# A change to a kernel

A Trainium2 kernel in Tile for eight cores. Each change is traced through the code before it is run; then its result is given, and at the end why.

## The inputs

From the reference program:

~~~python
D_MODEL = 1024
BATCH = 1
SEQ = 256
DEPTH = 2
CTX_LEN = 256
GRID_W = 64
ROPE_BASE = 10000.0
NORM_EPS = 1e-6
LN_EPS = 1e-5
NEG_INF = -1e30
N_MOD = 9
FFN_RES = 0.5
D_FF = 2816
A_HEADS = 8
A_KV_HEADS = 2
A_HEAD_DIM = 64
A_WINDOW = 128
A_BLOCK = 128
B_CH = 512
B_KERNEL = 31
A_Q_W = A_HEADS * A_HEAD_DIM
A_KV_W = A_KV_HEADS * A_HEAD_DIM
AB_IN_W = A_Q_W + 2 * A_KV_W + 2 * B_CH
AB_OUT_W = A_Q_W + B_CH
C_HEADS = 8
C_Q_LORA = 256
C_KV_LORA = 256
C_NOPE = 128
C_ROPE = 64
C_V = 128
C_BLOCK = 128
kernel_name = "hybrid_prefix_dit_macaron_block"
_drawn_inputs = setup_float32
def setup_float32(seed: int = 0) -> dict:
    key = jax.random.key(0)
    ks = jax.random.split(key, 32)
    f32 = jnp.float32
    n_even = (DEPTH + 1) // 2
    n_odd = DEPTH // 2
    def w(k, shape, fan_in, gain=1.0):
        return jax.random.normal(k, shape, f32) * (gain * fan_in ** -0.5)
    def ones_noise(k, shape):
        return 1.0 + 0.02 * jax.random.normal(k, shape, f32)
    def small(k, shape):
        return 0.02 * jax.random.normal(k, shape, f32)
    return {
        "x": jax.random.normal(ks[0], (BATCH, SEQ, D_MODEL), f32),
        "c": jax.random.normal(ks[1], (BATCH, D_MODEL), f32),
        "ctx": jax.random.normal(ks[2], (BATCH, CTX_LEN, D_MODEL), f32),
        "c_ctx": jax.random.normal(ks[3], (D_MODEL,), f32),
        "w_mod": w(ks[4], (DEPTH, D_MODEL, N_MOD * D_MODEL), D_MODEL, 0.5),
        "b_mod": small(ks[5], (DEPTH, N_MOD * D_MODEL)),
        "g_norm": ones_noise(ks[6], (DEPTH, 3, D_MODEL)),
        "ffn_w_in": w(ks[7], (DEPTH, 2, D_MODEL, 2 * D_FF), D_MODEL),
        "ffn_w_out": w(ks[8], (DEPTH, 2, D_FF, D_MODEL), D_FF),
        "ab_w_in": w(ks[9], (n_even, D_MODEL, AB_IN_W), D_MODEL),
        "a_sink": 0.5 * jax.random.normal(ks[10], (n_even, A_HEADS), f32),
        "b_w_dw": w(ks[11], (n_even, B_KERNEL, B_CH), B_KERNEL),
        "b_b_dw": small(ks[12], (n_even, B_CH)),
        "b_ln_g": ones_noise(ks[13], (n_even, B_CH)),
        "b_ln_b": small(ks[14], (n_even, B_CH)),
        "ab_w_out": w(ks[15], (n_even, AB_OUT_W, D_MODEL), AB_OUT_W),
        "c_w_dq": w(ks[16], (n_odd, D_MODEL, C_Q_LORA), D_MODEL),
        "c_g_q": ones_noise(ks[17], (n_odd, C_Q_LORA)),
        "c_w_uq": w(ks[18], (n_odd, C_Q_LORA, C_HEADS * (C_NOPE + C_ROPE)), C_Q_LORA),
        "c_w_dkv": w(ks[19], (n_odd, D_MODEL, C_KV_LORA + C_ROPE), D_MODEL),
        "c_g_kv": ones_noise(ks[20], (n_odd, C_KV_LORA)),
        "c_w_uk": w(ks[21], (n_odd, C_KV_LORA, C_HEADS * C_NOPE), C_KV_LORA),
        "c_w_uv": w(ks[22], (n_odd, C_KV_LORA, C_HEADS * C_V), C_KV_LORA),
        "c_w_o": w(ks[23], (n_odd, C_HEADS * C_V, D_MODEL), C_HEADS * C_V),
        "g_final": ones_noise(ks[24], (D_MODEL,)),
    }
def setup_float32(seed=0):
    import zlib
    import numpy as np
    out = dict(_drawn_inputs(seed))
    spreads = {}
    factors = {'b_mod': 2.697,
     'g_norm': 8.0,
     'a_sink': 8.0,
     'b_b_dw': 28.725,
     'b_ln_g': 37.213,
     'b_ln_b': 41.964,
     'c_g_q': 8.0,
     'c_g_kv': 22.354,
     'g_final': 23.341}
    for name, (base, spread) in spreads.items():
        noise = np.random.default_rng([zlib.crc32(name.encode()), seed]).standard_normal(out[name].shape)
        drawn = base * np.exp(spread * noise) if base else spread * noise
        out[name] = __import__('jax').numpy.asarray(drawn.astype(out[name].dtype))
    for name, factor in factors.items():
        out[name] = (out[name] * factor).astype(out[name].dtype)
    return out
def setup_inputs():
    return {k: jnp.asarray(v).astype(jnp.bfloat16) for k, v in setup_float32(0).items()}
~~~

## The kernel

This version passes the check below. Parts that the changes do not touch are left out, as marked.

~~~python
from contextlib import ExitStack
import ml_dtypes
import numpy as np
import concourse.bass as bass
from concourse import mybir
BF = mybir.dt.bfloat16
F16 = mybir.dt.float16
F32 = mybir.dt.float32
ALU = mybir.AluOpType
ACT = mybir.ActivationFunctionType
AX = mybir.AxisListType
GROUPS = [list(range(8))]
SHARD = ("core_a", "core_b", "hbm")
FF = 352
FFC = [(0, 128), (128, 128), (256, 96)]
ACTS = 0.125
def input_shard_spec():
    return {
        "ffn_w_out": (None, None, SHARD, None),
        "a_sink": (None, SHARD),
        "b_w_dw": (None, None, SHARD),
        "b_b_dw": (None, SHARD),
# ... lines 23 to 29 left out
def rope_np():
    t = np.arange(256)
    inv = 10000.0 ** (-np.arange(0, 32, 2, dtype=np.float32) / 32)
    ar = (t // 64).astype(np.float32)[:, None] * inv
    ac = (t % 64).astype(np.float32)[:, None] * inv
    ang = np.concatenate([ar, ar, ac, ac], axis=-1).astype(np.float32)
    return np.cos(ang).astype(np.float32), np.sin(ang).astype(np.float32)
def rot_np(n):
    m = np.zeros((n, n), np.float32)
    for b in range(0, n, 32):
        for i in range(16):
            m[b + 16 + i, b + i] = -1.0
            m[b + i, b + 16 + i] = 1.0
    return m
class Clock:
    def __init__(self):
        self.free = {e: 0.0 for e in ("T", "V", "A", "P", "D")}
        self.writes, self.reads, self.slots, self.born = {}, {}, {}, {}
    @staticmethod
    def span(ap):
        (pitch, _), *rest = ap.ap
        off = ap.offset % pitch if isinstance(ap.offset, int) and pitch else 0
        return off, off + sum((n - 1) * abs(st) for st, n in rest) + 1
    def ready(self, ap, eng):
        lo, hi = self.span(ap)
        t = self.born.get(ap.name, 0.0)
        for a, b, f, e in self.writes.get(ap.name, ()):
            if a < hi and lo < b:
                hop = 0 if e == eng == "T" else 125 if e == eng else 200 if e == "T" else 0 if e == "D" else 150
                t = max(t, f + hop)
        return t
    def run(self, eng, cost, outs, ins):
        t = self.free[eng]
        for ap in ins:
            t = max(t, self.ready(ap, eng))
        for ap in list(outs) + list(ins):
            if str(ap.space).startswith("PS"):
# ... lines 67 to 70 left out
        end = t + cost
        self.free[eng] = end
        for ap in outs:
            lo, hi = self.span(ap)
# ... lines 75 to 80 left out
    def arrive(self, ap, t):
        lo, hi = self.span(ap)
        self.writes.setdefault(ap.name, []).append((lo, hi, t, "D"))
    def bank(self, tag, n, name):
        q = self.slots.setdefault(tag, [])
        if len(q) >= n:
            old = q[-n]
            t = max([f for _, _, f, _ in self.writes.get(old, ())] + list(self.reads.get(old, {}).values()) + [0.0])
            self.born[name] = t + 150
        q.append(name)
class Timed:
    def __init__(self, eng, key, clock, last):
        self.eng, self.key, self.clock, self.last = eng, key, clock, last
    def __getattr__(self, op):
        f = getattr(self.eng, op)
        def call(*args, **kw):
            i = f(*args, **kw)
            aps = [a for a in list(args) + list(kw.values()) if hasattr(a, "ap") and hasattr(a, "space")]
            outs, ins = aps[:1], aps[1:]
            if "accum_out" in kw:
                outs.append(kw["accum_out"])
                ins = [a for a in ins if a is not kw["accum_out"]]
            n = 1
            for d in (ins[0] if op.startswith("reduce") else outs[0]).shape[1:]:
                n *= d
            psum = any(str(a.space).startswith("PS") for a in outs + ins)
            wide = any("32" in str(a.dtype) for a in aps)
            ptr = sum(1 for a in ins if len(a.shape) == 2 and a.shape[1] == 1 and n > 1)
            if self.key == "T":
                cost = max(25, n * 0.512) * (4 if "32" in str(ins[0].dtype) else 1)
                if outs[0].shape[0] == 32 and n >= 64 and outs[0].ap[0][1] == 32 and ins[0].shape[0] == 128:
                    cost /= 4
            elif self.key == "V":
                cost = 65 + n * (1.04 if wide or psum else 0.52) + 50 * (ptr > 0)
            elif self.key == "A":
                cost = (50 if psum else 95) + n * 0.83 + 93 * ptr
            elif kw.get("op") == ALU.pow:
                cost = 345 + 160 * n
            else:
                cost = 100 + n * (0.6 if op == "memset" else 1.75)
            end = self.clock.run(self.key, cost, outs, ins)
            if self.key in "VA":
                self.last["gate"] = (getattr(i, "inst", getattr(i, "ins", i)), end)
            return i
        return call
def kernel(tc, ins, outs):
    nc = tc.nc
    st = ExitStack()
    wp = st.enter_context(tc.sbuf_pool(name="wp", bufs=1))
    sb = st.enter_context(tc.sbuf_pool(name="sb", bufs=1))
    ps = st.enter_context(tc.psum_pool(name="ps", bufs=1))
    clk = Clock()
    last = {}
    V, A, P, T = (Timed(e, k, clk, last) for e, k in ((nc.vector, "V"), (nc.scalar, "A"), (nc.gpsimd, "P"), (nc.tensor, "T")))
    def bank(tag, dt=F32):
        n = {"w": 4, "ms": 3, "fill": 1}[tag]
        t = ps.tile([128, 512 if dt == F32 else 1024], dt, name="b_" + tag, tag=tag, bufs=n)
        clk.bank(tag, n, t[:].name)
        return t
    pid = nc.sync.partition_id()
    loaded = [1200.0]
    def dma(out, in_, eng=None, small=False):
        i = (eng or nc.sync).dma_start(out=out, in_=in_)
        if out.name in tiles:
            n = 1
            for d in out.shape:
                n *= d
            run = out.ap[-1][1] * (4 if "32" in str(out.dtype) else 2)
            loaded[0] += max(10 if small else 50, n * (4 if "32" in str(out.dtype) else 2) / (350 if run >= 512 else 180))
            clk.arrive(out, loaded[0] + 1900)
        return i
    class Known:
        def __contains__(self, name):
            return True
    tiles = Known()
    cosn, sinn = rope_np()
    ident_d = nc.inline_tensor(np.eye(128, dtype=np.float32).astype(ml_dtypes.bfloat16), "c_ident")
    perm_d = nc.inline_tensor(rot_np(128).astype(ml_dtypes.bfloat16), "c_perm")
    cs_d = nc.inline_tensor(
        np.stack([np.tile(cosn.T, (2, 1)), np.tile(sinn.T, (2, 1))], 1).astype(np.float32), "c_cs")
    csr_d = nc.inline_tensor(np.stack([cosn, sinn], 1).astype(np.float32), "c_csr")
    q = np.arange(256)
    mk = np.where(np.abs(q[:, None] - q[None, :]) <= 128, 0.0, -1e30).astype(ml_dtypes.bfloat16)
    mask_d = nc.inline_tensor(mk, "c_mask")
    pending, arrived = [], set()
    def after(inst, earlier, why):
        tc.add_manual_dep(inst, earlier, mybir.DependencyInfo(mybir.DependencyClass.Sync, mybir.DependencyReason.DATA),
                          reason=why)
    def raw(i):
        return getattr(i, "inst", getattr(i, "ins", i))
    def load(out, in_, key):
        pending.append((key, out, in_))
    def issue(gate=None):
        key, out, in_ = pending.pop(0)
        t = loaded[0]
        i = raw(dma(out=out, in_=in_))
        if gate is not None:
            after(i, gate.name, "load pacing")
        if all(k != key for k, _, _ in pending):
            arrived.add(key)
        return loaded[0] - t
    def need(key):
        while key not in arrived:
            issue()
    def adma(out, in_):
        return dma(out, in_, nc.scalar, small=True)
    cc16 = wp.tile([16, 128], BF, name="cc16")
    adma(out=cc16[0:8], in_=ins["c"][0].rearrange("(k p) -> k p", p=128))
    adma(out=cc16[8:16], in_=ins["c_ctx"][:].rearrange("(k p) -> k p", p=128))
    xin = {}
    for s in ("h", "x"):
        xin[s] = sb.tile([128, 2, 1024], BF, name="xin_" + s, tag="yb_" + s)
    def load_xin(s, a):
        src = ins["ctx" if s == "h" else "x"][0].rearrange("(a p) d -> p a d", p=128)
        dma(out=xin[s][:, a], in_=src[:, a])
    load_xin("h", 0)
    load_xin("h", 1)
    ident = wp.tile([128, 128], BF, name="ident")
    adma(out=ident[:], in_=ident_d[:])
    wm = ins["w_mod"]
    wm0a = wp.tile([128, 8, 256], BF, name="wm0a")
    dma(out=wm0a[:], in_=wm[0].rearrange("(k p) n -> p k n", p=128)[:, :, bass.ds(pid * 256, 256)])
    bm0 = wp.tile([1, 256], BF, name="bm0")
    dma(out=bm0[:], in_=ins["b_mod"][0:1, bass.ds(pid * 256, 256)])
    sma = wp.tile([48, 128], BF, name="sma")
    adma(out=sma[:], in_=ins["g_norm"][:].rearrange("l n (c p) -> (l n c) p", p=128))
    wi, wo = {}, {}
    def alloc_ffn(l, j):
        wi[l, j] = wp.tile([128, 8, 2, FF], BF, name=f"wi{l}{j}", tag="wi00" if l + j in (0, 2) else f"wi{l}{j}")
        wo[l, j] = wp.tile([128, 3, 1024], BF, name=f"wo{l}{j}", tag="wo00" if l + j in (0, 2) else f"wo{l}{j}")
    def load_ffn_in(l, j):
        src = ins["ffn_w_in"][l, j].rearrange("(k p) (g n) -> p k g n", p=128, g=2)
        for g in range(2):
            for k in range(0, 8, 4):
                load(wi[l, j][:, k:k + 4, g], src[:, k:k + 4, g, bass.ds(pid * FF, FF)], ("wi", l, j))
    def load_ffn_out(l, j):
        src = ins["ffn_w_out"][l, j]
        load(wo[l, j][:, 0:2], src[0:256].rearrange("(k p) n -> p k n", p=128), ("wo", l, j))
        load(wo[l, j][0:96, 2], src[256:352], ("wo", l, j))
    alloc_ffn(0, 0)
    load_ffn_in(0, 0)
# ... lines 222 to 226 left out
    wm0b = wp.tile([128, 8, 896], BF, name="wm0b", tag="big")
    srcm = wm[0].rearrange("(k p) n -> p k n", p=128)
    for k in range(0, 8, 2):
        load(wm0b[:, k:k + 2], srcm[:, k:k + 2, bass.ds(pid * 896 + 2048, 896)], "wm0b")
    bm0b = wp.tile([1, 896], BF, name="bm0b")
    load(bm0b[:], ins["b_mod"][0:1, bass.ds(pid * 896 + 2048, 896)], "wm0b")
    xown = {}
    for s, nm in (("h", "ctx"), ("x", "x")):
        xown[s] = wp.tile([32, 1024], BF, name="xown_" + s)
        load(xown[s][:], ins[nm][0, bass.ds(pid * 32, 32), :], "xown")
    smb = wp.tile([128, 128], BF, name="smb")
    P.memset(smb[:], 0.0)
    load(smb[0:8], ins["g_final"][:].rearrange("(c p) -> c p", p=128), "smb")
    load(smb[8:10], ins["c_g_kv"][0].rearrange("(c p) -> c p", p=128), "smb")
    load(smb[10:12], ins["c_g_q"][0].rearrange("(c p) -> c p", p=128), "smb")
    load(smb[64:95, 0:64], ins["b_w_dw"][0], "smb")
    load(smb[95:96, 0:64], ins["b_ln_g"][:], "smb")
    load(smb[96:97, 0:64], ins["b_ln_b"][:], "smb")
    sink = wp.tile([128, 1], BF, name="sink")
    load(sink[:], ins["a_sink"][:].broadcast_to([128, 1]), "smb")
    bdw = wp.tile([1, 64], BF, name="bdw")
    load(bdw[:], ins["b_b_dw"][:], "smb")
    perm = wp.tile([128, 128], BF, name="perm")
    load(perm[:], perm_d[:], "wab")
    wab = wp.tile([128, 8, 320], BF, name="wab")
    srcab = ins["ab_w_in"][0].rearrange("(k p) n -> p k n", p=128)
    kv = pid // 4
    for i, off in enumerate((pid * 64, kv * 64 + 512, pid * 64 + 768, pid * 64 + 1280, kv * 64 + 640)):
        load(wab[:, :, i * 64:(i + 1) * 64], srcab[:, :, bass.ds(off, 64)], "wab")
    cs = wp.tile([128, 2, 256], F32, name="cs")
    load(cs[:], cs_d[:], "wab")
    mask = wp.tile([128, 2, 256], BF, name="mask")
    load(mask[:], mask_d[:].rearrange("(a p) k -> p a k", p=128), "wab")
    csr = wp.tile([32, 2, 64], F32, name="csr")
    load(csr[:], csr_d[bass.ds(pid * 32, 32)], "wab")
    wabo = wp.tile([128, 1024], BF, name="wabo")
    load(wabo[0:64], ins["ab_w_out"][0, bass.ds(pid * 64, 64), :], "wabo")
    load(wabo[64:128], ins["ab_w_out"][0, bass.ds(pid * 64 + 512, 64), :], "wabo")
    alloc_ffn(0, 1)
    load_ffn_in(0, 1)
    load_ffn_out(0, 1)
    wm1 = wp.tile([128, 8, 1152], BF, name="wm1")
    srcm1 = wm[1].rearrange("(k p) n -> p k n", p=128)
    for k in range(8):
        load(wm1[:, k], srcm1[:, k, bass.ds(pid * 1152, 1152)], "wm1")
    bm1 = wp.tile([1, 1152], BF, name="bm1")
    load(bm1[:], ins["b_mod"][1:2, bass.ds(pid * 1152, 1152)], "wm1")
    alloc_ffn(1, 0)
    load_ffn_in(1, 0)
    load_ffn_out(1, 0)
    wdd = wp.tile([128, 8, 576], BF, name="wdd")
# ... lines 278 to 280 left out
    wuq = wp.tile([128, 2, 192], BF, name="wuq")
    load(wuq[:], ins["c_w_uq"][0].rearrange("(k p) n -> p k n", p=128), "wu")
    wuk = wp.tile([128, 2, 128], BF, name="wuk")
    load(wuk[:], ins["c_w_uk"][0].rearrange("(k p) n -> p k n", p=128), "wu")
    wuv = wp.tile([128, 2, 128], BF, name="wuv")
    load(wuv[:], ins["c_w_uv"][0].rearrange("(k p) n -> p k n", p=128), "wu")
    wco = wp.tile([128, 1024], BF, name="wco")
    load(wco[:], ins["c_w_o"][0], "wco")
    st.enter_context(tc.manual_schedule(engines={mybir.EngineType.PE, mybir.EngineType.Activation, mybir.EngineType.DVE}))
    id16 = wp.tile([128, 128], F16, name="id16")
    V.tensor_copy(id16[:], ident[:])
    idf = wp.tile([32, 32], F32, name="idf")
    V.tensor_copy(idf[:], ident[0:32, 0:32])
    onesb = wp.tile([128, 1], BF, name="onesb")
    P.memset(onesb[:], 1.0)
    mhalf = wp.tile([128, 4], F32, name="mhalf")
    P.memset(mhalf[:], -0.5)
    onerow = wp.tile([1, 128], BF, name="onerow")
    P.memset(onerow[:], 1.0)
    brow = wp.tile([1, 4], BF, name="brow")
    P.memset(brow[:], 0.0)
    P.memset(brow[:, 0:2], 1.0)
    def tanh_half(out, in_):
        A.activation(out, in_, ACT.Tanh, scale=0.5)
    cps = bank("ms", BF)
    T.transpose(cps[:, 0:16], cc16[:], ident[0:16, 0:16])
    cth = wp.tile([128, 16], F32, name="cth")
    tanh_half(cth[:], cps[:, 0:16])
    csl = wp.tile([128, 16], F32, name="csl")
    V.scalar_tensor_tensor(csl[:], cth[:], 1.0, cps[:, 0:16], op0=ALU.add, op1=ALU.mult)
    V.tensor_scalar(csl[:], csl[:], 0.5, None, op0=ALU.mult)
    cst = wp.tile([128, 8, 4], F16, name="cst")
    csv = csl[:].rearrange("p (s k) -> p k s", s=2)
    V.tensor_copy(cst[:, :, 0:2], csv)
    V.tensor_tensor(cst[:, :, 2:4], csv, cst[:, :, 0:2], op=ALU.subtract)
    def collective(dst, src, stream, repeat=None, rearrange=None):
        with tc.collective(replica_groups=GROUPS, shared_outs=[dst], sems=1, stream=stream) as cc:
            (recv,) = cc.sems
            inc = cc.remote_dma_broadcast_einops(dst, src, remote_sem=recv, repeat=repeat, rearrange=rearrange)
            cc.wait_inc(recv, inc, acquire=[dst])
        n = 1
        for d in src.shape:
            n *= d
        n *= (4 if "32" in str(src.dtype) else 2) * (8 if repeat else 1)
        clk.arrive(dst, max(clk.ready(src, "D"), clk.free["P"]) + 570 + max(100, n / 360) + 570)
    me = {}
    def mod_piece(wt, bt, ncol, name, then=None):
        nb = ncol // 128
        tp = bank("ms")
        for b in range(nb):
            o = tp[:, 4 * b:4 * b + 4]
            for k in range(8):
                T.matmul(o, lhsT=wt[:, k, 128 * b:128 * b + 128], rhs=cst[:, k], start=(k == 0), stop=False)
            T.matmul(o, lhsT=bt[:, 128 * b:128 * b + 128], rhs=brow[:], start=False, stop=True)
            yield
        tv = tp[:, 0:4 * nb].rearrange("p (b s) -> p b s", s=4)
        mhi = sb.tile([128, nb, 2], F32, name="mh_" + name)
        V.tensor_copy(mhi[:], tv[:, :, 0:2])
        mine = sb.tile([128, nb, 2], F32, name="mm_" + name)
        V.tensor_tensor(mine[:], mhi[:], tv[:, :, 2:4], op=ALU.add)
        every = wp.tile([128, 8, 2 * nb], F32, name="me_" + name)
        collective(every[:], mine[:].rearrange("p b s -> p (b s)"), "m", repeat="R p f -> S p R f")
        me[name] = every[:].rearrange("p r (b s) -> p (r b) s", s=2)
        if then is not None:
            then()
        yield C, every[:]
    smt = wp.tile([128, 48], F32, name="smt")
    smtb = wp.tile([128, 128], F32, name="smtb")
    def gcol(l, n):
        return smt[:, (l * 3 + n) * 8:(l * 3 + n) * 8 + 8]
    SI = {"x": 0, "h": 1}
    Am, Bm = {}, {}
    def set_mods(l, n, shift, scale):
        t = wp.tile([128, 8, 2], F32, name=f"A{l}{n}")
        V.scalar_tensor_tensor(t[:], scale, 1.0, gcol(l, n).unsqueeze(2).broadcast_to([128, 8, 2]),
                               op0=ALU.add, op1=ALU.mult)
        Am[l, n] = t
        Bm[l, n] = shift
    gates = {}
    def set_gate(l, n, ap, mult):
        t = wp.tile([128, 8, 2], F32, name=f"G{l}{n}")
        V.tensor_scalar(t[:], ap, mult, None, op0=ALU.mult)
        gates[l, n] = t
    C = "chain"
# ... lines 365 to 367 left out
    def first_norm(s):
        ss = wp.tile([128, 2], F32, name="ss0_" + s)
        ms = wp.tile([128, 2], F32, name="ms0_" + s)
        rs = wp.tile([128, 2], F32, name="rs0_" + s)
        dg = sb.tile([128, 2, 128], F16, name="dg0", bufs=2)
        for a in range(2):
            junk = sb.tile([128, 1024], BF, name="junk")
# ... lines 375 to 377 left out
        for a in range(2):
            V.tensor_scalar(dg[:, a], id16[:], rs[:, a:a + 1], None, op0=ALU.mult)
        yield C, dg[:], xin[s][:]
        xm = sb.tile([128, 8, 256], F16, name="xm0_" + s, tag="a2_" + s)
        xm0[s] = xm
        tps = []
        def evac():
            c0, tp = tps.pop(0)
            for c in (c0, c0 + 1):
                sc, bi = Am[0, 0][:, c, SI[s]:SI[s] + 1], Bm[0, 0][:, c, SI[s]:SI[s] + 1]
                src = tp[:, (c - c0) * 256:(c - c0) * 256 + 256]
                if c0 % 4:
                    A.activation(xm[:, c], src, ACT.Identity, scale=sc, bias=bi)
                else:
                    V.tensor_scalar(xm[:, c], src, sc, bi, op0=ALU.mult, op1=ALU.add)
        if s == "x":
            yield "wait", ("A", 0, 0)
        for c0 in range(0, 8, 2):
            if len(tps) == 3 or (s == "x" and len(tps) == 1):
                yield "wait", ("A", 0, 0)
                evac()
            tp = bank("w")
            for c in (c0, c0 + 1):
                for a in range(2):
                    o = (c - c0) * 256 + a * 128
                    T.matmul(tp[:, o:o + 128], lhsT=xin[s][:, a, c * 128:c * 128 + 128], rhs=dg[:, a],
                             start=True, stop=True)
            tps.append((c0, tp))
            yield
        while tps:
            evac()
    xhi, xlo = {}, {}
    def residual(s):
        tp = bank("ms", BF)
        for c in range(8):
            T.transpose(tp[:, c * 32:c * 32 + 32], xown[s][:, c * 128:c * 128 + 128], ident[0:32, 0:32])
        xhi[s] = wp.tile([128, 256], BF, name="xhi_" + s)
        xlo[s] = wp.tile([128, 256], F16, name="xlo_" + s)
        V.tensor_copy(xhi[s][:], tp[:, 0:256])
    def evac_y(pb, d, half, ybuf, gate, eng):
        src = pb[:, half * 256:half * 256 + 256].rearrange("p (S t) -> p S t", t=32)
        if eng:
            A.activation(ybuf[:, :, d], src, ACT.Copy, scale=1.0 if gate is None else gate[:, d])
        elif gate is None:
            V.tensor_copy(ybuf[:, :, d], src)
        else:
            V.tensor_scalar(ybuf[:, :, d], src, gate[:, d], None, op0=ALU.mult)
    def ffn(s, l, j, rhs, gate):
        yield "load", ("wi", l, j)
        yield "load", ("wo", l, j)
        w, w2 = wi[l, j], wo[l, j]
        act = sb.tile([128, 3, 256], F16, name="act_" + s)
        for c, (o, m) in enumerate(FFC):
# ... lines 431 to 439 left out
            th = sb.tile([128, 256], F32, name="th", bufs=2)
            tanh_half(th[0:m], pb[0:m, 0:256])
            sg = sb.tile([128, 256], F32, name="sg", bufs=2)
# ... lines 443 to 445 left out
        ybuf = sb.tile([128, 8, 8, 32], F16, name="yb_" + s, tag="yb_" + s)
        def mm(pb, d, c, first, last):
            m = FFC[c][1]
            T.matmul(pb[:, (d % 2) * 256:(d % 2) * 256 + 256], lhsT=w2[0:m, c, d * 128:d * 128 + 128],
                     rhs=act[0:m, c], start=first, stop=last)
        pbs = [bank("w"), bank("w")]
        for i in range(2):
            for e in range(2):
                for c in range(2):
                    mm(pbs[i], 2 * i + e, c, c + e == 0, False)
        yield C, act[:, 2]
        for i in range(2):
            for e in range(2):
                mm(pbs[i], 2 * i + e, 2, False, e == 1)
            for e in range(2):
                evac_y(pbs[i], 2 * i + e, e, ybuf, gate, i == 0)
        yield
        for ds, eng in (((4, 5), 1), ((6,), 0), ((7,), 1)):
            pb = bank("w")
            for d in ds:
                for c in range(3):
                    mm(pb, d, c, c == 0, c == 2)
            for d in ds:
                evac_y(pb, d, d % 2, ybuf, gate, eng)
            yield
        return ybuf
    def reduce_add(s, ybuf, gate=None):
        a2 = sb.tile([128, 8, 256], F16, name="a2_" + s, tag="a2_" + s)
        collective(a2[:], ybuf[:].rearrange("p S d t -> p S (d t)"), "a" + s, rearrange="R p S f -> S p R f")
        yield C, a2[:]
        rd = bank("ms")
        if gate is None:
            T.matmul(rd[:, 0:256], lhsT=ident[:], rhs=xhi[s][:], start=True, stop=False)
            T.matmul(rd[:, 0:256], lhsT=id16[:], rhs=xlo[s][:], start=False, stop=False)
        else:
            yield "wait", gate
        for r in range(8):
            T.matmul(rd[:, 0:256], lhsT=id16[:], rhs=a2[:, r], start=(gate is not None and r == 0), stop=(r == 7))
        if gate is None:
            return rd[:, 0:256].rearrange("p (c t) -> p c t", t=32)
        xg = sb.tile([128, 8, 32], F32, name="xgt")
        V.tensor_tensor(xg[:], rd[:, 0:256].rearrange("p (c t) -> p c t", t=32),
                        gate_of(*gate[1:], s).broadcast_to([128, 8, 32]), op=ALU.mult)
        V.tensor_tensor(xg[:], xg[:], xhi[s][:].rearrange("p (c t) -> p c t", t=32), op=ALU.add)
        return xg[:]
    def norm(s, xr, Amod, Bmod, out):
        sq = sb.tile([128, 8, 32], BF, name="sq_" + s)
        A.activation(sq[:], xr, ACT.Square)
        xa = sb.tile([128, 8, 32], F32, name="xa_" + s)
        V.tensor_tensor(xa[:], xr, Amod.broadcast_to([128, 8, 32]), op=ALU.mult)
        yield C, sq[:]
        sp = bank("ms")
        for c in range(8):
            T.matmul(sp[0:32, 0:1], lhsT=sq[:, c], rhs=onesb[:], start=(c == 0), stop=(c == 7))
        ms = sb.tile([32, 1], F32, name="ms_" + s)
        V.tensor_scalar(ms[:], sp[0:32, 0:1], 1.0 / 1024, 1e-6, op0=ALU.mult, op1=ALU.add)
        rs = sb.tile([32, 1], F32, name="rs_" + s)
        P.tensor_tensor(rs[:], ms[:], mhalf[0:32, 0:1], op=ALU.pow)
        if Bmod is not None:
            hi = xhi[s][:].rearrange("p (c t) -> p c t", t=32)
            A.copy(hi, xr)
            V.tensor_tensor(xlo[s][:].rearrange("p (c t) -> p c t", t=32), xr, hi, op=ALU.subtract)
        yield C, rs[:]
        rb = bank("ms")
        T.matmul(rb[:, 0:32], lhsT=rs[:].broadcast_to([32, 128]), rhs=idf[:], start=True, stop=True)
        rbb = rb[:, 0:32].unsqueeze(1).broadcast_to([128, 8, 32])
        if Bmod is None:
            V.tensor_tensor(out, xa[:], rbb, op=ALU.mult)
            return
        xb = sb.tile([128, 8, 32], F32, name="xb_" + s)
        V.tensor_tensor(xb[:], xa[:], rbb, op=ALU.mult)
        V.tensor_tensor(out, xb[:], Bmod.broadcast_to([128, 8, 32]), op=ALU.add)
    def norm_own(s, xr, l, n):
        xo = sb.tile([128, 8, 32], F16, name="xo_" + s)
        i = SI[s]
        yield "wait", ("A", l, n)
        yield from norm(s, xr, Am[l, n][:, :, i:i + 1], Bm[l, n][:, :, i:i + 1], xo[:])
        return xo
    def norm_gather(s, xr, l, n):
        xo = yield from norm_own(s, xr, l, n)
        g = sb.tile([128, 8, 256], F16, name="xg_" + s, tag="xg_" + s)
        collective(g[:], xo[:].rearrange("p c t -> p (c t)"), "g" + s, repeat="R p f -> S p R f")
        yield C, g[:]
        stage[s] += 1
        gv = g[:].rearrange("p r (c t) -> p r c t", t=32)
        return lambda k: gv[:, :, k, :]
    def gate_of(l, n, s):
        return gates[l, n][:, :, SI[s]:SI[s] + 1]
    wtap = wp.tile([128, 16], F32, name="wtap")
    dtap = wp.tile([128, 16, 64], BF, name="dtap")
    id2 = wp.tile([128, 64], BF, name="id2")
    lngb = wp.tile([64, 2], F32, name="lngb")
    sinkf = wp.tile([128, 2], F32, name="sinkf")
    def conv_consts():
        P.memset(wtap[:], 0.0)
        V.tensor_scalar(wtap[0:64, :], smtb[0:64, 64:96:2], 0.5, None, op0=ALU.mult)
        V.tensor_scalar(wtap[64:128, 0:15], smtb[64:128, 65:95:2], 0.5, None, op0=ALU.mult)
        V.tensor_copy(id2[0:64], ident[0:64, 0:64])
        V.tensor_copy(id2[64:128], ident[64:128, 64:128])
        P.tensor_tensor(dtap[:], id2[:].unsqueeze(1).broadcast_to([128, 16, 64]),
                        wtap[:].unsqueeze(2).broadcast_to([128, 16, 64]), op=ALU.mult)
        V.tensor_scalar(lngb[:], smtb[0:64, 95:97], 0.5, None, op0=ALU.mult)
        V.tensor_copy(sinkf[:, 0:1], sink[:])
        V.tensor_scalar(sinkf[:, 1:2], sinkf[:, 0:1], -1.0, None, op0=ALU.mult)
    kT = wp.tile([64, 512], F16, name="kT")
    vA = wp.tile([128, 4, 64], F16, name="vA")
    qTs = {}
    def ab_in(s, rhs):
# ... lines 554 to 559 left out
        qT = wp.tile([64, 256], F16, name="qT_" + s)
        qTs[s] = qT
        if s == "x":
            qk = sb.tile([128, 256], F16, name="qk16")
            A.copy(qk[:], pq[:, 0:256])
            t1 = sb.tile([128, 256], F32, name="rt1")
# ... lines 566 to 577 left out
        if s == "x":
            yield C, qk[:]
            pr = bank("ms")
            T.matmul(pr[:, 0:256], lhsT=perm[:], rhs=qk[:], start=True, stop=True)
            t2 = sb.tile([128, 256], F32, name="rt2")
            V.tensor_tensor(t2[:], pr[:, 0:256], cs[:, 1], op=ALU.mult)
# ... lines 584 to 587 left out
    def conv(s, rhs, cat):
# ... lines 589 to 593 left out
        sgm = sb.tile([64, 256], F32, name="sgm")
        tanh_half(sgm[:], pa[64:128, 0:256])
        y2 = wp.tile([128, 286], F16, name="y2_" + s)
# ... lines 597 to 601 left out
        for a in range(2):
            for j in range(16):
                T.matmul(pc[:, a * 64:a * 64 + 64], lhsT=y2[:, a * 128 + 2 * j:a * 128 + 2 * j + 128],
                         rhs=dtap[:, j], start=(j == 0), stop=False)
            T.matmul(pc[:, a * 64:a * 64 + 64], lhsT=onerow[:], rhs=bdw[:], start=False, stop=True)
        yc = sb.tile([128, 2, 64], F32, name="yc_" + s)
        stt = sb.tile([128, 4], F32, name="stt_" + s)
        A.copy(yc[:], pc[:, 0:128].rearrange("p (a d) -> p a d", a=2))
        V.reduce_sum(stt[:, 0:2], yc[:], axis=AX.X)
        for a in range(2):
            junk = sb.tile([128, 64], F32, name="junk2")
            A.activation(junk[:], yc[:, a], ACT.Square, accum_out=stt[:, 2 + a:3 + a])
        sta = sb.tile([128, 8, 4], F32, name="sta_" + s)
        collective(sta[:], stt[:], "c" + s, repeat="R p f -> S p R f")
        yield C, sta[:]
        sm4 = sb.tile([128, 4], F32, name="sm4_" + s)
        V.reduce_sum(sm4[:], sta[:].rearrange("p r f -> p f r"), axis=AX.X)
        mu = sb.tile([128, 4], F32, name="mu_" + s)
        V.tensor_scalar(mu[:], sm4[:], 1.0 / 512, None, op0=ALU.mult)
        m2 = sb.tile([128, 2], F32, name="m2_" + s)
# ... lines 622 to 624 left out
        rs = sb.tile([128, 2], F32, name="rsc_" + s)
        P.tensor_tensor(rs[:], m2[:], mhalf[:, 0:2], op=ALU.pow)
        yield "sleep", rs[:]
        z = sb.tile([128, 2, 64], F16, name="z_" + s)
# ... lines 629 to 632 left out
        for a in range(2):
            T.matmul(pz[0:64, a * 128:a * 128 + 128], lhsT=z[:, a], rhs=id16[:], start=True, stop=True)
        zz = sb.tile([64, 256], F32, name="zz")
        V.tensor_scalar(zz[:], pz[0:64, 0:256], lngb[:, 0:1], lngb[:, 1:2], op0=ALU.mult, op1=ALU.add)
        th = sb.tile([64, 256], F32, name="zth")
# ... lines 638 to 640 left out
    def soft1(S, nk, scale, sinkcol):
        rm = sb.tile([128, 1], F32, name="rm", bufs=2)
        V.reduce_max(rm[:], S[:, 0:nk], axis=AX.X)
        nm = sb.tile([128, 1], F32, name="nm", bufs=2)
        if sinkcol is not None:
            V.tensor_scalar(nm[:], rm[:], -scale, sinkcol[:, 1:2], op0=ALU.mult, op1=ALU.min)
        else:
            V.tensor_scalar(nm[:], rm[:], -scale, None, op0=ALU.mult)
        Pm = sb.tile([128, 512], F16, name="Pm", bufs=2)
        den = sb.tile([128, 1], F32, name="den", bufs=2)
        if sinkcol is not None:
            es = sb.tile([128, 1], F32, name="es", bufs=2)
            A.activation(es[:], sinkcol[:, 0:1], ACT.Exp, bias=nm[:, 0:1])
        A.activation(Pm[:, 0:nk], S[:, 0:nk], ACT.Exp, scale=scale, bias=nm[:, 0:1], accum_out=den[:])
        return Pm, den, (es if sinkcol is not None else None)
    def soft2(Pm, den, es):
        if es is not None:
            V.tensor_tensor(den[:], den[:], es[:], op=ALU.add)
        ri = sb.tile([128, 1], F32, name="ri", bufs=2)
        V.reciprocal(ri[:], den[:])
        dg = sb.tile([128, 128], F16, name="dga", bufs=2)
        V.tensor_scalar(dg[:], id16[:], ri[:, 0:1], None, op0=ALU.mult)
        return dg
    def attention(s, scores, nk, scale, vtile, vc, vd, cat, sinkcol, middle=None):
        sf = []
        for a in range(2):
            S = bank("w")
            scores(a, S)
            sf.append(soft1(S, nk, scale, sinkcol))
            yield
        if middle is not None:
            yield from middle
        for a in range(2):
# ... lines 674 to 677 left out
            for c in range(nk // 128):
                T.matmul(pt[:, c * 128:c * 128 + 128], lhsT=Pm[:, c * 128:c * 128 + 128], rhs=dg[:], start=True, stop=True)
            pts = sb.tile([128, 512], F16, name="pts", bufs=2)
            if a:
# ... lines 682 to 695 left out
    def proj_out(s, cat, w, gate):
        ybuf = sb.tile([128, 8, 8, 32], F16, name="yb_" + s, tag="yb_" + s)
        yield C, cat[:]
        for ds, eng in (((0, 1), 1), ((2, 3), 0), ((4, 5), 1), ((6,), 0), ((7,), 0)):
            pb = bank("w")
            for d in ds:
                o = (d % 2) * 256
                T.matmul(pb[:, o:o + 256], lhsT=w[:, d * 128:d * 128 + 128], rhs=cat[:], start=True, stop=True)
            for d in ds:
                evac_y(pb, d, d % 2, ybuf, gate, eng)
            yield
        return ybuf
    knT = wp.tile([128, 512], F16, name="knT")
    krT = wp.tile([64, 512], F16, name="krT")
    vC = wp.tile([128, 4, 128], F16, name="vC")
    qn = wp.tile([128, 256], F16, name="qn")
    qr = wp.tile([64, 256], F16, name="qr")
    def latent(s, xr):
# ... lines 714 to 721 left out
        ss = sb.tile([32, 2], F32, name="lss_" + s)
        junk = sb.tile([32, 256], F32, name="junk3")
        A.activation(junk[:], pk[0:32, 0:256], ACT.Square, accum_out=ss[:, 0:1])
        if s == "x":
# ... lines 726 to 729 left out
            junk = sb.tile([32, 256], F32, name="junk3")
            A.activation(junk[:], pq[0:32, 0:256], ACT.Square, accum_out=ss[:, 1:2])
        n = len(parts)
        lt = sb.tile([32, 5, 128], F16, name="lt_" + s)
        P.memset(lt[:, 2], 0.0)
        if s == "x":
            kr = pk[0:32, 256:320]
            t1 = sb.tile([32, 64], F32, name="kt1")
            V.tensor_tensor(t1[:], kr, csr[:, 0], op=ALU.mult)
            t2 = sb.tile([32, 64], F32, name="kt2")
# ... lines 740 to 750 left out
        ms = sb.tile([32, 2], F32, name="lms_" + s)
        V.tensor_scalar(ms[:, 0:n], ss[:, 0:n], 1.0 / 256, 1e-6, op0=ALU.mult, op1=ALU.add)
        rs = sb.tile([32, 2], F32, name="lrs_" + s)
# ... lines 754 to 759 left out
        for i in range(nb):
            T.transpose(tp[:, i * 32:i * 32 + 32], lt[:, i], id16[0:32, 0:32])
        pay = sb.tile([128, 5, 32], F16, name="pay_" + s)
        for i in range(nb):
# ... lines 764 to 771 left out
        g = wp.tile([128, 8, nb * 32], F16, name="lg_" + s)
        collective(g[:], pay[:, 0:nb].rearrange("p a t -> p (a t)"), "g" + s, repeat="R p f -> S p R f")
        yield C, g[:]
        return g[:].rearrange("p r (a t) -> p r a t", t=32)
    def mla_kv(s, g):
        yield "load", "wu"
        k0 = 0 if s == "x" else 256
        if s == "x":
# ... lines 780 to 782 left out
            q16 = sb.tile([64, 256], F16, name="q16")
# ... lines 784 to 792 left out
        if s == "x":
            pr = bank("ms")
            T.matmul(pr[0:64, 0:256], lhsT=perm[0:64, 0:64], rhs=q16[:], start=True, stop=True)
            t1 = sb.tile([128, 256], F32, name="rt1")
            V.tensor_tensor(t1[0:64], pn[0:64, 256:512], cs[0:64, 0], op=ALU.mult)
            t2 = sb.tile([128, 256], F32, name="rt2")
# ... lines 799 to 809 left out
    def final(xr):
        fin = sb.tile([128, 8, 32], BF, name="fin")
        yield from norm("x", xr, smtb[:, 0:8].unsqueeze(2), None, fin[:])
        tp = bank("w", BF)
        for c in range(8):
            T.transpose(tp[0:32, c * 128:c * 128 + 128], fin[:, c], ident[:])
        fo = sb.tile([32, 1024], BF, name="fo")
        V.tensor_copy(fo[:, 0:512], tp[0:32, 0:512])
        A.copy(fo[:, 512:1024], tp[0:32, 512:1024])
        fa = wp.tile([32, 8, 1024], BF, name="fa", tag="big")
        collective(fa[:], fo[:], "gx", repeat="R p f -> S p R f")
        nc.sync.dma_start(out=outs[0][0].rearrange("(r p) d -> p r d", p=32), in_=fa[:])
    def start_loads():
        loaded[0] = max(loaded[0], last["gate"][1] + 1300)
        while "wo" not in [k[0] for k in arrived]:
            issue(last["gate"][0])
    def mods():
        yield C, wm0a[:]
        yield from mod_piece(wm0a, bm0, 256, "0a", start_loads)
        sps = bank("ms", BF)
        T.transpose(sps[:, 0:48], sma[:], ident[0:48, 0:48])
        V.tensor_copy(smt[:], sps[:, 0:48])
        set_mods(0, 0, me["0a"][:, 0:8], me["0a"][:, 8:16])
        flags.add(("A", 0, 0))
        yield "load", "wm0b"
        yield C, wm0b[:, 7]
        yield "load", "smb"
        yield C, bdw[:]
        V.tensor_copy(smb[64:97, 64:128], smb[64:97, 0:64])
        sps = bank("ms", BF)
        T.transpose(sps[:, 0:128], smb[:], ident[:])
        V.tensor_copy(smtb[:], sps[:, 0:128])
        conv_consts()
        yield "load", "xown"
        for s in ("h", "x"):
            residual(s)
        yield
        yield from mod_piece(wm0b, bm0b, 896, "0b")
        m0 = me["0b"]
        set_gate(0, 0, m0[:, 0:8], 0.5 / ACTS)
        flags.add(("G", 0, 0))
        set_mods(0, 1, m0[:, 8:16], m0[:, 16:24])
        flags.add(("A", 0, 1))
        gates[0, 1] = m0[:, 24:32]
        set_mods(0, 2, m0[:, 32:40], m0[:, 40:48])
        flags.add(("A", 0, 2))
        set_gate(0, 2, m0[:, 48:56], 0.5 / ACTS)
        yield "wait", ("ffn01", "h")
        yield "load", "wm1"
        yield C, wm1[:, 7], bm1[:]
        yield from mod_piece(wm1, bm1, 1152, "1")
        m1 = me["1"]
        set_gate(1, 0, m1[:, 16:24], 0.5 / ACTS)
        gates[1, 1] = m1[:, 40:48]
        set_gate(1, 2, m1[:, 64:72], 0.5 / ACTS)
        for n in range(3):
            set_mods(1, n, m1[:, 24 * n:24 * n + 8], m1[:, 24 * n + 8:24 * n + 16])
            flags.add(("A", 1, n))
        yield
    def stream(s):
        if s == "x":
            yield "load", "xin_x"
        yield C, xin[s][:]
        yield from first_norm(s)
        yield C, xm0[s][:]
        yb = yield from ffn(s, 0, 0, lambda k: xm0[s][:, k], None)
        flags.add(("ffn00", s))
        if s == "x":
# ... lines 878 to 882 left out
        yield "load", "wab"
        yield "load", "smb"
        cat = sb.tile([128, 256], F16, name="cat_" + s)
        procs["c" + s] = conv(s, rhs, cat)
        ready["c" + s] = (0.0, 0)
        stage["c" + s] = stage[s]
        yield C, rhs(0)
# ... lines 890 to 892 left out
        def scores(a, S):
            qs = qTs[s][:, a * 128:a * 128 + 128]
            if s == "x":
                T.matmul(S[:, 0:512], lhsT=qs, rhs=kT[:], start=True, stop=False)
                T.matmul(S[:, 0:256], lhsT=ident[:], rhs=mask[:, a], start=False, stop=True)
            else:
                T.matmul(S[:, 0:256], lhsT=qs, rhs=kT[:, 256:512], start=True, stop=True)
        yield from attention(s, scores, 512 if s == "x" else 256, 0.125, vA, [0, 1, 2, 3] if s == "x" else [2, 3],
                             64, cat, sinkf)
# ... lines 902 to 917 left out
        cat = sb.tile([128, 256], F16, name="cat_x")
        def scores2(a, S):
            T.matmul(S[:], lhsT=qn[:, a * 128:a * 128 + 128], rhs=knT[:], start=True, stop=False)
            T.matmul(S[:], lhsT=qr[:, a * 128:a * 128 + 128], rhs=krT[:], start=False, stop=True)
        yield from attention(s, scores2, 512, 192 ** -0.5, vC, [0, 1, 2, 3], 128, cat, None)
        yield "load", "wco"
# ... lines 924 to 929 left out
    procs = {"m": mods(), "h": stream("h"), "x": stream("x")}
    ready = {n: (0.0, 1) for n in procs}
    blocked = {}
    fill = bank("fill")
    warm = wp.tile([128, 256], F16, name="warm")
    P.memset(warm[:], 1.0)
    next_load = 0.0
    while procs:
        now = clk.free["T"]
        while pending and ("A", 0, 0) in flags and next_load <= now:
            gate, t = last["gate"]
            loaded[0] = max(loaded[0], t + 1300)
            next_load = max(next_load, now) + 1.5 * issue(gate)
        for n in [n for n, f in blocked.items() if f in flags]:
            del blocked[n]
        n = min((p for p in procs if p not in blocked),
                key=lambda p: (max(ready[p][0] - now, 0), ready[p][1], stage[p], p))
        idle = ready[n][0] - now
        if idle > 500:
            for _ in range(int(idle * 0.6 / 131)):
                T.matmul(fill[:, 0:256], lhsT=id16[:], rhs=warm[:], start=True, stop=True)
        try:
            step = next(procs[n])
        except StopIteration:
            del procs[n]
            continue
        if step is None:
            ready[n] = (clk.free["T"], 1)
        elif step[0] == "load":
            need(step[1])
        elif step[0] == "wait":
            if step[1] not in flags:
                blocked[n] = step[1]
        else:
            ready[n] = (max(clk.ready(a, "T") for a in step[1:]), 0)
    st.close()
~~~

## The check

Each version is built for the chip and then run in the instruction-level simulator with its race detector on. The run must end, and the outputs must be finite and agree with the reference within bounds. A version can fail by a data race, a semaphore race, a deadlock, NaN or inf, wrong values, a read of memory that it has not written, or a refusal by the build. The simulator fills memory that was never written with NaN and refuses most reads of bytes that still belong to an earlier tile. Tile gives a tile its slot at its first write; tiles of one tag take their slots in the order in which the code first writes them, while other ready work may be reordered; a deadlock over slots is found when the kernel is built.

## Change 1, to the kernel above

~~~diff
--- before.py
+++ after.py
@@ -156,6 +156,11 @@
     cosn, sinn = rope_np()
     ident_d = nc.inline_tensor(np.eye(128, dtype=np.float32).astype(ml_dtypes.bfloat16), "c_ident")
     perm_d = nc.inline_tensor(rot_np(128).astype(ml_dtypes.bfloat16), "c_perm")
+    fold_np = np.zeros((128, 2, 32), np.float32)
+    for i in range(128):
+        for b in range(2):
+            fold_np[i, b, 16 * b + i % 16] = 1.0
+    fold_d = nc.inline_tensor(fold_np.astype(ml_dtypes.bfloat16), "c_fold")
     cs_d = nc.inline_tensor(
         np.stack([np.tile(cosn.T, (2, 1)), np.tile(sinn.T, (2, 1))], 1).astype(np.float32), "c_cs")
     csr_d = nc.inline_tensor(np.stack([cosn, sinn], 1).astype(np.float32), "c_csr")
@@ -246,6 +251,8 @@
     load(sink[:], ins["a_sink"][:].broadcast_to([128, 1]), "smb")
     bdw = wp.tile([1, 64], BF, name="bdw")
     load(bdw[:], ins["b_b_dw"][:], "smb")
+    fold = wp.tile([128, 2, 32], BF, name="fold")
+    load(fold[:], fold_d[:], "smb")
     perm = wp.tile([128, 128], BF, name="perm")
     load(perm[:], perm_d[:], "wab")
     wab = wp.tile([128, 8, 320], BF, name="wab")
@@ -324,7 +331,7 @@
         n *= (4 if "32" in str(src.dtype) else 2) * (8 if repeat else 1)
         clk.arrive(dst, max(clk.ready(src, "D"), clk.free["P"]) + 570 + max(100, n / 360) + 570)
     me = {}
-    def mod_piece(wt, bt, ncol, name, then=None):
+    def mod_piece(wt, bt, ncol, name, rest, then=None):
         nb = ncol // 128
         tp = bank("ms")
         for b in range(nb):
@@ -332,7 +339,7 @@
             for k in range(8):
                 T.matmul(o, lhsT=wt[:, k, 128 * b:128 * b + 128], rhs=cst[:, k], start=(k == 0), stop=False)
             T.matmul(o, lhsT=bt[:, 128 * b:128 * b + 128], rhs=brow[:], start=False, stop=True)
-            yield
+            yield "rest", rest
         tv = tp[:, 0:4 * nb].rearrange("p (b s) -> p b s", s=4)
         mhi = sb.tile([128, nb, 2], F32, name="mh_" + name)
         V.tensor_copy(mhi[:], tv[:, :, 0:2])
@@ -471,16 +478,22 @@
         return ybuf
     def reduce_add(s, ybuf, gate=None):
         a2 = sb.tile([128, 8, 256], F16, name="a2_" + s, tag="a2_" + s)
-        collective(a2[:], ybuf[:].rearrange("p S d t -> p S (d t)"), "a" + s, rearrange="R p S f -> S p R f")
+        collective(a2[:], ybuf[:].rearrange("(h l) S d t -> h l S (d t)", l=16), "a" + s, rearrange="R h l S f -> S (R l) h f")
         yield C, a2[:]
         rd = bank("ms")
         if gate is None:
-            T.matmul(rd[:, 0:256], lhsT=ident[:], rhs=xhi[s][:], start=True, stop=False)
-            T.matmul(rd[:, 0:256], lhsT=id16[:], rhs=xlo[s][:], start=False, stop=False)
+            for j in range(4):
+                o = slice(32 * j, 32 * j + 32)
+                T.matmul(rd[o, 0:256], lhsT=ident[:, o], rhs=xhi[s][:], start=True, stop=False)
+            for j in range(4):
+                o = slice(32 * j, 32 * j + 32)
+                T.matmul(rd[o, 0:256], lhsT=id16[:, o], rhs=xlo[s][:], start=False, stop=False)
         else:
             yield "wait", gate
-        for r in range(8):
-            T.matmul(rd[:, 0:256], lhsT=id16[:], rhs=a2[:, r], start=(gate is not None and r == 0), stop=(r == 7))
+        for b in range(2):
+            for j in range(4):
+                T.matmul(rd[32 * j:32 * j + 32, 0:256], lhsT=fold[:, b], rhs=a2[:, 2 * j + b],
+                         start=(gate is not None and b == 0), stop=(b == 1))
         if gate is None:
             return rd[:, 0:256].rearrange("p (c t) -> p c t", t=32)
         xg = sb.tile([128, 8, 32], F32, name="xgt")
@@ -825,7 +838,7 @@
             issue(last["gate"][0])
     def mods():
         yield C, wm0a[:]
-        yield from mod_piece(wm0a, bm0, 256, "0a", start_loads)
+        yield from mod_piece(wm0a, bm0, 256, "0a", 0, start_loads)
         sps = bank("ms", BF)
         T.transpose(sps[:, 0:48], sma[:], ident[0:48, 0:48])
         V.tensor_copy(smt[:], sps[:, 0:48])
@@ -844,7 +857,7 @@
         for s in ("h", "x"):
             residual(s)
         yield
-        yield from mod_piece(wm0b, bm0b, 896, "0b")
+        yield from mod_piece(wm0b, bm0b, 896, "0b", 400)
         m0 = me["0b"]
         set_gate(0, 0, m0[:, 0:8], 0.5 / ACTS)
         flags.add(("G", 0, 0))
@@ -857,7 +870,7 @@
         yield "wait", ("ffn01", "h")
         yield "load", "wm1"
         yield C, wm1[:, 7], bm1[:]
-        yield from mod_piece(wm1, bm1, 1152, "1")
+        yield from mod_piece(wm1, bm1, 1152, "1", 1000)
         m1 = me["1"]
         set_gate(1, 0, m1[:, 16:24], 0.5 / ACTS)
         gates[1, 1] = m1[:, 40:48]
@@ -955,6 +968,8 @@
             continue
         if step is None:
             ready[n] = (clk.free["T"], 1)
+        elif step[0] == "rest":
+            ready[n] = (clk.free["T"] + step[1], 1)
         elif step[0] == "load":
             need(step[1])
         elif step[0] == "wait":
~~~

### Trace

1. The hunks, in order.
 - `fold_np` / `fold_d`: a [128, 2, 32] bf16 inline constant with a one at `[i, b, 16*b + i%16]`.
 - `fold`: a new `wp` tile, 2·32·2 = 128 bytes per partition, queued under key "smb".
 - `mod_piece`: gains `rest` before `then`; its per-block `yield` becomes `yield "rest", rest`.
 - `reduce_add`: the collective's source view and einops string change. The matmuls into `rd` (tag "ms") become 32-partition ones.
 - Three `mod_piece` call sites pass 0, 400 and 1000.
 - The driver loop gains a "rest" branch that sets `ready[n]`.

2. `fold`: is it written before it is read? `load(fold[:], fold_d[:], "smb")` only queues the DMA; `issue` emits it. The printed `yield "load", "smb"` in `stream` stands after the left-out lines 878-882, where the first `reduce_add` presumably sits. That call must be gated: the ungated path reads `xlo`, which first gets data in `norm`, and ("G", 0, 0) is the only G flag. The gated path does `yield "wait", gate` before the fold matmuls. In `mods`, `yield "load", "smb"` runs before `flags.add(("G", 0, 0))`. `need` pops until no "smb" entry is pending, and `fold` is the last of them. The write is therefore traced before every read.

3. Shapes of the transfer. `ybuf` is [128, 8, 8, 32]; the view is h=8, l=16, S=8, f=256. The string `R h l S f -> S (R l) h f` gives receiver S 8·16 = 128 partitions, then 8, then 256. That equals `a2` [128, 8, 256]. So `a2[16R+l, h, f]` holds core R's `ybuf[16h+l, S, f]`. Each sender fills 16 partitions × 8 × 256, and R = 0..7 covers partitions 0-15, 16-31, up to 112-127 without overlap. Nothing of `a2` stays unwritten.

4. Is the source view addressable? For one receiver the destination order is l, h, f, so the source steps one partition for l and sixteen for h. The Trainium skill's DMA page says that an SBUF-side pattern whose non-leading dim steps whole partitions builds and runs but mis-addresses on the chip. The advice there is separate DMAs. Whether `remote_dma_broadcast_einops` splits by h into separate transfers, each 16 contiguous partitions, is not printed. The einops contract names exactly the wanted mapping. This remains an open risk, not a shown fault.

5. Arithmetic of the fold. For j, b the matmul gives row 32j+m = sum over i of `fold[i, b, m] * a2[i, 2j+b]`.
 - j=0, b=0: rows 0-15 get the sum over R of `a2[16R+l, 0]`, which is partition l. Rows 16-31 get zero.
 - j=0, b=1: rows 16-31 get h=1, partitions 16-31. Rows 0-15 gain zero.
 - j=1, b=1: h=3, rows 48-63, matching 16·3.
 - j=3, b=1: h=7, rows 112-127, matching 16·7.
 Every output partition receives the sum of eight cores once. The values match the old eight identity matmuls up to fp32 order.

6. Residual part: `lhsT=ident[:, o]` is [128, 32], so the output row m is `xhi` row 32j+m, written to `rd[32j+m]`. The `id16` one is the same with `xlo`. The K of 128 matches, and bf16 stationary against fp16 moving already occurs in `T.matmul(pr[:, 0:256], lhsT=perm[:], rhs=qk[:], ...)`.

7. Do four `start=True` matmuls in one bank erase each other? The zero region on trn2 is the 2 KiB bank times the quadrants written. Each output is exactly one quadrant at partition 0, 32, 64 or 96. Ungated: start for j=0..3, then the `xlo` and fold matmuls accumulate per quadrant. Gated: `start` is true at b=0 once per j, and b=1 adds. No partial sum is cleared. The four are column tiles over all 128 rows, and different column tiles may write one bank at once. The reader on VectorE or ScalarE follows the matmuls through Tile's dependencies. The concern ends on the region rule.

8. `mod_piece` arguments: `"0a", 0, start_loads` binds rest=0, then=start_loads. `"0b", 400` and `"1", 1000` leave `then` None. All three calls carry the new parameter.

9. Driver: "rest" gives `(clk.free["T"] + step[1], 1)`. With 0 this equals the old None branch. It is tested before "load", and no "rest" tuple falls into the final `else`. An all-idle state still picks the minimum, so the loop makes progress. With 1000, idle exceeds 500 and int(1000·0.6/131) = 4 `fill` matmuls are emitted into their own bank, whose operands are written.

10. Can the longer rest cause a slot deadlock? `tp = bank("ms")` is held from the first block until `mhi` and `mine` read it. PE is under `manual_schedule`, so its order is the traced order. "ms" has three slots. A fourth "ms" tile first written while `tp` and two others are still live would wait on matmuls behind it on PE.

11. Piece "0b": seven blocks, six rests between blocks plus one after. `first_norm` takes bank("w"), and the printed part of `ffn` takes "w" too. Each stream then stops at `yield "wait", gate` before writing `rd`. That gate is set after the piece. Lines of `ffn` are partly left out, but no printed "ms" tile of a stream is first written here.

12. Piece "1": nine blocks of nine matmuls, about 9·(225+1000) = 11 µs against roughly 2 µs before. It starts after ("ffn01", "h"). h then writes one `rd` and stops at `yield "wait", ("A", l, n)` for layer 1, keeping `rd` live. Slots: `tp`, h `rd`, one left. If x is already in its second FFN, its only later "ms" tile before its own wait on ("A", 1, 0) is its `rd`, the third. That fits.

13. If x is still before its `norm` for n=2, it would write `rd` and `sp` while `tp` and h `rd` are live, a fourth tile, and the cycle closes. Which case holds follows from the simulated clock. h's FFN occupies PE for about 72·131 ns = 9.4 µs. Chain steps of x carry priority 0 over h's plain yields, so x advances during it. With a lag below that, x is already inside its FFN. Parts of `stream`, `attention` and `conv` are left out, so the lag cannot be fixed; the printed scheduling favours the safe case.

14. Space: 128 bytes more per partition in `wp`; the total cannot be formed, and growth is small.

15. Weighing: the fold algebra, written bits, first writes and call signatures all close. Two risks remain: the three "ms" slots during piece "1", and the lowering of the partition-splitting source. The riskiest new access is the fold matmul reading `a2[:, 2 * j + b]`, closed by the mapping `S (R l) h f` with `fold[i, b, 16*b + i%16]`. The forecast is a pass, with a slot deadlock as the likeliest failure.

Verdict before the run: it passes the check (chance of passing: 69 in 100).

### Result

The version was refused by the build.

~~~text
AssertionError: an SBUF operand that walks partition rows in a dim other than its first is built with AP.rearrange_multi_partition, not passed as a plain AP: AP(tensor=Tile(name='yb_h_410', shape=VecI64([128, 8, 8, 32]), dtype=dt.float16, base_partition=0, manual_sbuf_range=None, manual_base_name=None, donated_from=None), offset=0, ap=[[32768, 8], [2048, 16], [256, 8], [1, 256]], const_val=None, runtime_checks=(), dep_tracking_offset=None)
~~~

## Trying a fix

Step 4 raised this source view as an open risk. One `ybuf` row is 8·8·32 = 2048 elements, so [32768, 8] steps sixteen partitions and [2048, 16] walks rows in the second dim. It needs `AP.rearrange_multi_partition`; `Clock.span` reads `ap.offset`, so the timing gets plain `ybuf[:]`.

~~~diff
--- before.py
+++ after.py
@@ -321,9 +321,11 @@
     V.tensor_copy(cst[:, :, 0:2], csv)
     V.tensor_tensor(cst[:, :, 2:4], csv, cst[:, :, 0:2], op=ALU.subtract)
-    def collective(dst, src, stream, repeat=None, rearrange=None):
+    def collective(dst, src, stream, repeat=None, rearrange=None, whole=None):
         with tc.collective(replica_groups=GROUPS, shared_outs=[dst], sems=1, stream=stream) as cc:
             (recv,) = cc.sems
             inc = cc.remote_dma_broadcast_einops(dst, src, remote_sem=recv, repeat=repeat, rearrange=rearrange)
             cc.wait_inc(recv, inc, acquire=[dst])
+        if whole is not None:
+            src = whole
         n = 1
         for d in src.shape:
@@ -479,5 +481,6 @@
     def reduce_add(s, ybuf, gate=None):
         a2 = sb.tile([128, 8, 256], F16, name="a2_" + s, tag="a2_" + s)
-        collective(a2[:], ybuf[:].rearrange("(h l) S d t -> h l S (d t)", l=16), "a" + s, rearrange="R h l S f -> S (R l) h f")
+        collective(a2[:], ybuf[:].rearrange_multi_partition("(h l) S d t -> h l S (d t)", l=16), "a" + s,
+                   rearrange="R h l S f -> S (R l) h f", whole=ybuf[:])
         yield C, a2[:]
         rd = bank("ms")
~~~

The transfer keeps shape [8, 16, 8, 256] and the mapping `fold` needs, built as the message names. After the `with` block `src` becomes the plain view of the same 128·8·8·32 elements, so `n` and the ready time are unchanged and `Clock.span` finds its `offset`. The other collectives leave `whole` at None. No tile is added. What weighs against it is a slot deadlock over the three "ms" banks during piece "1". Chance of passing: 82 in 100.

The patched version passed the check.

The run confirms that the declared form of the source view and the plain `ybuf[:]` for the clock build, and that values, races and slots pass the check; the patched version was not run on a chip. The patch cures the refusal and takes back no part of the change. The runs tested no hunk alone, so the `whole=` argument is not proven necessary by them. The code shows no second place.

## Why change 1 failed

The rule that decides the case comes from the message: an SBUF operand whose access pattern walks partition rows in a dim other than its first is refused as a plain AP. The Trainium skill's SBUF and DMA pages give its ground: partitions come from dim 0 alone, and later steps run along the same partition. Before the change, `"p S d t -> p S (d t)"` kept all partitions in dim 0.

On a chip. The build refuses this version, so no program exists and nothing reaches a chip.

The trace in hindsight. Step 4 went wrong. It noted that "the source steps one partition for l and sixteen for h", cited the DMA page against such a pattern, and then closed with "This remains an open risk, not a shown fault". It left open whether the broadcast splits a plain AP by h, and the trace still forecast a pass. The warning was enough to rank a refusal or a mis-address first; the exact assertion text is printed nowhere in the kernel. Step 15 instead ranked a slot deadlock as the likeliest failure. The patched version keeps the rests and "ms" tiles and passed, so that deadlock does not occur there.

Step 12 says "nine blocks of nine matmuls, about 9·(225+1000)" correctly. Step 13's "about 72·131 ns" for h's FFN is plausible: the printed output side has 8·3 = 24 matmuls of 256 columns, and 3 chunks, 2 halves and 8 k values would give the other 48, likely in the left-out lines. It does not fix the lag between the streams, as the step itself says. Step 3's mapping and the fold algebra of step 5 stand.

To carry over. When a change splits an SBUF operand's partition axis with a plain `rearrange`, write out the step and count of each dim; if any dim after the first steps whole rows, an operand of this broadcast must be built with `rearrange_multi_partition`, or the build refuses it. For a plain DMA the skill's page warns of a pattern that builds and mis-addresses instead.
